# A change to a kernel

A Trainium2 kernel in raw Bass. Each change is traced through the code before it is run; then its result is given, and at the end why.

## The inputs

From the reference program:

~~~python
D_MODEL = 1024
BATCH = 1
SEQ = 256
DEPTH = 1
HEAD_DIM = 64
DIL_PAIRS = ((128, 1), (512, 4), (2048, 16))
DIL_HEADS_PER_GROUP = 4
DIL_HEADS = DIL_HEADS_PER_GROUP * len(DIL_PAIRS)
DIL_WIDTH = DIL_HEADS * HEAD_DIM
DIL_OUT_WIDTH = DIL_HEADS_PER_GROUP * HEAD_DIM
SWA_WINDOW = 128
SWA_Q_HEADS = 8
SWA_KV_HEADS = 2
SWA_Q_WIDTH = SWA_Q_HEADS * HEAD_DIM
SWA_KV_WIDTH = SWA_KV_HEADS * HEAD_DIM
ROPE_THETA = 500000.0
ROPE_DIM = HEAD_DIM // 4
D_FF = 4 * D_MODEL
BLOCK = 128
EPS = 1e-6
NEG = -1e30
IN_SIZES = (DIL_WIDTH, DIL_WIDTH, DIL_WIDTH, SWA_Q_WIDTH, SWA_KV_WIDTH, SWA_KV_WIDTH, D_MODEL, D_MODEL)
IN_WIDTH = sum(IN_SIZES)
DEPTH_2 = 2
MIX_WIDTH = D_MODEL
DIFF_WIDTH = MIX_WIDTH // 2
DIFF_HEADS = DIFF_WIDTH // (2 * HEAD_DIM)
SWA_WIDTH = MIX_WIDTH - DIFF_WIDTH
SWA_Q_HEADS_2 = SWA_WIDTH // HEAD_DIM
SWA_GROUP = SWA_Q_HEADS_2 // SWA_KV_HEADS
WINDOW = 128
D_FF_2 = ((8 * D_MODEL // 3 + 127) // 128) * 128
ROPE_THETA_2 = 10000.0
LN_EPS = 1e-5
def setup_inputs(seed=0):
    out = dict(first_inputs(seed))
    for name, value in second_inputs(seed + 1).items():
        if name != "x":
            out[name + "_2"] = value
    return out
def setup_inputs(seed=0):
    import zlib
    import numpy as np
    out = dict(_drawn_inputs(seed))
    spreads = {}
    factors = {'ln1_g': 8.0,
     'q_norm_a': 8.0,
     'k_norm_a': 8.0,
     'q_norm_b': 8.0,
     'k_norm_b': 8.0,
     'sinks': 64.0,
     'ln2_g': 9.488,
     'diff_lambda_2': 2.891,
     'diff_subln_g_2': 8.0,
     'swa_sink_2': 64.0}
    for name, (base, spread) in spreads.items():
        noise = np.random.default_rng([zlib.crc32(name.encode()), seed]).standard_normal(out[name].shape)
        drawn = base * np.exp(spread * noise) if base else spread * noise
        out[name] = __import__('jax').numpy.asarray(drawn.astype(out[name].dtype))
    for name, factor in factors.items():
        out[name] = (out[name] * factor).astype(out[name].dtype)
    return out
~~~

## The kernel

This version passes the check below. Parts that the changes do not touch are left out, as marked.

~~~python
import math
from contextlib import ExitStack
import numpy as np
import concourse.bass as bass
from concourse import mybir
P = 128
TOK = 256
TT = TOK // P
DM = 1024
KD = DM // P
HD = 64
N1 = 5120
# ... lines 13 to 15 left out
OA_W = DIL_SLOTS * HD
# ... lines 17 to 19 left out
FF2 = 2816
LAYERS = 2
KV = 2
# ... lines 23 to 35 left out
BW = 512
# ... lines 37 to 46 left out
NORMS = ((24, 0), (24, 0), (10, QB1), (10, QB1))
MLP_S = FF1 // BW
FFN_H = BW // 2
FFN_S = FF2 // FFN_H
P_SQ, P_SKV, P_DQ, P_DK, P_DV, P_ALL = 0, 2, 3, 5, 7, 9
U_BRANCH = 2 * S1
U_WOUT1 = U_BRANCH + 3
U_MLP = U_WOUT1 + 4
# ... lines 55 to 58 left out
L_UNITS = L_FFN2 + 3 * FFN_S
U_ALL = U_LAYER + LAYERS * L_UNITS
UNITS = 16
XT1 = 4
QK1_TILES, QK2_TILES = 17, 13
# ... lines 64 to 69 stand in the diff
TURN_DQ, TURN_DK, VALUES_0, VALUES_1, FIRST_OUT, HEADS_0 = 3, 7, 10, 14, 15, 21
ATT_HI = {0: 6, 2: 7, 4: 8, 6: 9, 9: 10, 12: 11, 15: 12, 17: 13, 19: 14}
ATT_LO = {0: (6, 0), 1: (6, 1), 2: (7, 0), 3: (7, 1), 4: (8, 0), 5: (8, 1), 8: (9, 0), 9: (9, 1), 11: (10, 0), 12: (10, 1),
          16: (11, 0), 17: (11, 1), 18: (12, 0), 19: (12, 1), 20: (13, 0), 21: (13, 1), 24: (14, 0)}
ATT_ROPES = {0: (P_DQ, 0), 2: (P_DQ, 1), 4: (P_DK, 0), 6: (P_DK, 1)}
def mlp_up(s):
# ... lines 76 to 81 stand in the diff
    return 3 * s + 4 if s < FFN_S - 1 else 3 * s + 2
FIRST_RING, RING = (0, 1, 2, 3, 4), (2, 3, 5, 6, 0, 1)
SLOT_OF = [FIRST_RING[u % 5] if u < U_MLP else RING[(u - U_MLP) % 6] for u in range(U_ALL)]
def earlier(u):
    return max((v for v in range(u) if SLOT_OF[v] == SLOT_OF[u]), default=None)
# ... lines 87 to 96 left out
AX = mybir.AxisListType
def build(nc, x, positions, ln1_g, w_in, q_norm_a, k_norm_a, q_norm_b, k_norm_b, sinks, w_branch_a,
# ... lines 99 to 106 left out
    w_up_r = w_up[0].rearrange("(k p) n -> p k n", p=P)
# ... lines 108 to 115 left out
    with ctx:
        def sb(name, shape, dt=F32, at=None):
            if at is None:
                return ctx.enter_context(nc.sbuf_tensor(name, shape, dt))
            return nc.alloc_sbuf_tensor_at(name, shape, dt, offset=at)
        def sem(name):
            return ctx.enter_context(nc.semaphore(name))
        KB = 1024
        little_at = 16512
        at_xres = 229312 - 194 * KB
        at_xt, at_ht, at_spare = at_xres + 8 * KB, at_xres + 24 * KB, at_xres + 32 * KB
# ... lines 127 to 129 left out
        at_tail = at_att + 45 * KB
        hi_at = [at_ring + 16 * KB * j for j in range(4)] + [at_ht, at_gates, at_tail]
        raw_at = [a + 8 * KB for a in hi_at]
        assert raw_at[4] == at_spare and at_tail + 16 * KB <= at_att + 62 * KB
        raw = [sb(f"raw{j}", [P, UB], at=a) for j, a in enumerate(raw_at)]
        wlo = [sb(f"wlo{j}", [P, UB], F32R, at=a) for j, a in enumerate(raw_at)]
        whi = [sb(f"whi{j}", [P, UB], F32R, at=a) for j, a in enumerate(hi_at)]
# ... lines 137 to 142 stand in the diff
        ln_b = sb("ln_b", [P, DM], at=at_ln + 4 * KB)
        rope = sb("rope", [P, 4, 8 * ROPE2], at=at_rope)
        gates = sb("gates", [P, TT, 2 * DM], at=at_gates)
        proj1 = sb("proj1", [P, TT, QKV1], at=at_att)
        qkt1 = sb("qkt1", [P, QK1_TILES, TOK], at=at_att + 24 * KB)
        ebuf1 = [sb(f"ebuf1_{j}", [P, 3 * TOK], at=at_att + (41 + 3 * j) * KB) for j in range(3)]
        ptb1 = [sb(f"ptb1_{j}", [P, 3 * TOK], at=at_att + (50 + 3 * j) * KB) for j in range(2)]
        square1 = sb("square1", [P, 2 * DIL_W], at=at_att + 56 * KB)
        oat_hi = sb("oat_hi", [P, TT, TOK], F32R, at=at_att + 56 * KB)
        oat_lo = sb("oat_lo", [P, TT, TOK], F32R, at=at_att + 58 * KB)
        normed = sb("normed", [P, TT, DM], at=at_att)
        squares = sb("squares", [P, TT, DM], at=at_att)
# ... lines 155 to 160 stand in the diff
        ptb2 = [sb(f"ptb2_{j}", [P, 2 * TOK], at=at_att + (38 + 2 * j) * KB) for j in range(2)]
        maps = sb("maps", [P, HALF, TOK], at=at_ln)
        cos2 = sb("cos2", [P, 2, TT, HD], at=at_att + 42 * KB)
        sin2 = sb("sin2", [P, 2, TT, HD], at=at_att + 43 * KB)
        ot_hi = sb("ot_hi", [P, KD, TOK], F32R, at=at_ht)
# ... lines 166 to 174 left out
        ident = little("ident", [P, P])
# ... lines 176 to 198 left out
        scratch = little("scratch", [P, 1])
# ... lines 200 to 216 left out
        ps = ctx.enter_context(nc.psum_tensor("ps", [P, 8, BW], F32))
# ... lines 218 to 226 left out
        lo_done = sem("lo_done")
        used = sem("used")
# ... lines 229 to 269 left out
        hid_act = sem("hid_act")
        hid_ready = sem("hid_ready")
        hid_tr = sem("hid_tr")
        branch_tile0 = sem("branch_tile0")
        ht_hi_done = sem("ht_hi_done")
        ht_lo_done = sem("ht_lo_done")
        res_ready = sem("res_ready")
        mean_ready = sem("mean_ready")
        var_ready = sem("var_ready")
# ... lines 279 to 284 stand in the diff
                sp.wait_ge(used, EARLIER[u] + 1)
            sp.dma_start(dst, src).then_inc(loaded[SLOT_OF[u]], 32)
        def rows_of(u, k=4):
            return raw[SLOT_OF[u]][:, :].rearrange("p (k n) -> p k n", k=k)
        def load_strip(sp, u, w, col):
            for j in range(2):
# ... lines 291 to 297 stand in the diff
                for c in range(2):
                    sp.dma_start(rows_of(u + j)[:, :, c * FFN_H:(c + 1) * FFN_H],
                                 w[:, 4 * j:4 * j + 4, c * FF2 + s * FFN_H:c * FF2 + (s + 1) * FFN_H]
                                 ).then_inc(loaded[SLOT_OF[u + j]], 16)
        def load_window_rows(sp, u, l, col):
            if EARLIER[u] is not None:
                sp.wait_ge(used, EARLIER[u] + 1)
            for r in range(KV):
                row = BW + r * 4 * HD
                sp.dma_start(rows_of(u)[r * HD:(r + 1) * HD, :, :],
                             w_out_2[l, row:row + 4 * HD, col:col + BW].rearrange("(g d) n -> d g n", d=HD)
                             ).then_inc(loaded[SLOT_OF[u]], 16)
# ... lines 310 to 328 left out
        def _(sp):
            sp.dma_start(xres[:, 0, :], x_r[:, 0, :]).then_inc(x_loaded[0], 16)
            sp.dma_start(g_rows[:, :], ln1_g[0, :].rearrange("(k p) -> k p", p=P)).then_inc(g_rows_loaded, 16)
            for u in range(2):
                sp.dma_start(rows_of(u)[:, 0:2, :], w_in_r[:, 4 * u:4 * u + 2, 0:BW]).then_inc(half_loaded[u], 16)
                sp.dma_start(rows_of(u)[:, 2:4, :], w_in_r[:, 4 * u + 2:4 * u + 4, 0:BW]).then_inc(loaded[SLOT_OF[u]], 32)
# ... lines 335 to 339 left out
                load_rows(sp, U_BRANCH + 1 + j, wb_r[:, 2 * j:2 * j + 2, :])
            for s in range(2):
                load_strip(sp, U_WOUT1 + 2 * s, w_out_r, s * BW)
            sp.dma_start(ln_g[:, :], ln2_g[0, :].partition_broadcast(P)).then_inc(g_loaded, 16)
# ... lines 344 to 350 stand in the diff
            for j in range(2):
                load_rows(sp, mlp_down(MLP_S - 1) + j, w_down_r[MLP_S - 1, :, 2 * j:2 * j + 2, :])
            for l in range(LAYERS):
# ... lines 354 to 365 left out
            for t in range(TT):
                for h in range(2):
                    cols = slice(h * BW, (h + 1) * BW)
                    sp.wait_ge(xt_src, 4 * (XT1 + XT1 * LAYERS) + 2 * t + h + 1)
                    sp.dma_start(out_r[:, t, cols], xres[:, t, cols]).then_inc(stored, 16)
            sp.wait_ge(stored, 32 * TT)
        def scaled_hi(act, u, blocks):
            j = SLOT_OF[u]
            for b in blocks:
                cols, k = slice(b * BW, (b + 1) * BW), 4 * (u % 2) + b
                m = act.activation(whi[j][:, cols], raw[j][:, cols], ACT.Copy, scale=g_cols[:, k:k + 1])
            return m
        def scaled_lo(dve, u, blocks):
            j = SLOT_OF[u]
            for b in blocks:
                cols, k = slice(b * BW, (b + 1) * BW), 4 * (u % 2) + b
# ... lines 382 to 384 left out
        def half_split_hi(act, u, h):
            act.wait_ge(half_loaded[u] if h == 0 else loaded[SLOT_OF[u]], 16 if h == 0 else 32)
            scaled_hi(act, u, (2 * h, 2 * h + 1)).then_inc(half_hi if h == 0 else hi_done, 1)
        def half_split_lo(dve, u, h):
            dve.wait_ge(half_hi if h == 0 else hi_done, u + 1)
            scaled_lo(dve, u, (2 * h, 2 * h + 1)).then_inc(half_lo if h == 0 else lo_done, 1)
        def split_hi(act, u):
            j = SLOT_OF[u]
            act.wait_ge(loaded[j], 32 * TURN[u])
            if u < U_BRANCH:
                scaled_hi(act, u, range(4)).then_inc(hi_done, 1)
                return
            act.activation(whi[j][:, :], raw[j][:, :], ACT.Copy).then_inc(hi_done, 1)
        def split_lo(dve, u):
            j = SLOT_OF[u]
            dve.wait_ge(hi_done, u + 1)
            if u < U_BRANCH:
                scaled_lo(dve, u, range(4)).then_inc(lo_done, 1)
                return
            dve.tensor_tensor(wlo[j][:, :], raw[j][:, :], whi[j][:, :].bitcast(F32), ALU.subtract).then_inc(lo_done, 1)
        def split_lo_half(dve, u, h):
            j, part = SLOT_OF[u], slice(h * UB // 2, (h + 1) * UB // 2)
            dve.wait_ge(hi_done, u + 1)
            if u < U_BRANCH:
                m = scaled_lo(dve, u, (2 * h, 2 * h + 1))
            else:
                m = dve.tensor_tensor(wlo[j][:, part], raw[j][:, part], whi[j][:, part].bitcast(F32), ALU.subtract)
            if h == 1:
                m.then_inc(lo_done, 1)
# ... lines 414 to 510 left out
        def read_strip(act, done, parts, banks, func, scale):
            act.wait_ge(used, done)
            for t in range(TT):
                for col, width, dst in parts:
                    src, d = ps[:, banks[t], col:col + width], dst(t)
                    if len(d.shape) == 3:
                        src = src.rearrange("p (g d) -> p g d", d=HD)
# ... lines 518 to 594 left out
        def layer_exps(act, l, f):
            act.wait_ge(top_ready, UNITS * (l + 1) + f + 1)
            i, e = f % 4, ebuf2[f % 3]
            for r in range(KV):
                if f < HALF:
                    n, src = TOK + 1, e[:, r, 0:TOK + 1]
                else:
                    n, src = TOK, layer_set(f)[:, r, 0:TOK]
                m = act.activation(e[:, r, 0:n], src, ACT.Exp, bias=ntop[:, i, r:r + 1], accum_out=den[:, i, r:r + 1])
            m.then_inc(e_ready, 1)
        def layer_read_pt(act, l, f):
# ... lines 606 to 608 left out
            else:
                act.activation(maps[:, f - HALF, :], ps[:, 6, 0:TOK], ACT.Copy).then_inc(pt_out, 1)
# ... lines 611 to 624 left out
        def layer_read_qk(act, l, e, bank, tile, m):
            act.wait_ge(qk_tr, QK1_BANKS + QK2_BANKS * l + e + 1)
            act.activation(qkt2[:, tile:tile + m, :], ps[:, bank, 0:m * TOK].rearrange("p (k n) -> p k n", k=m),
                           ACT.Copy).then_inc(qk_out, 1)
        def read_window_v(act, l, t):
            act.wait_ge(rope_read, 8 * l + 3 + t)
            act.activation(proj2[:, t, SV2:SV2 + KV * HD], ps[:, 6 + t, KV * HD:2 * KV * HD], ACT.Copy).then_inc(v_read, 1)
        def read_diff_v(act, l, u, t):
            if t == 0:
                act.wait_ge(dv_tile, l + 1)
            else:
                act.wait_ge(used, u + L_PROJ + P_ALL)
            act.activation(proj2[:, t, DV2:DV2 + BW], ps[:, t, :], ACT.Copy).then_inc(v_read, 1)
        def heads_act(act, n, t):
            act.wait_ge(xt_tr, 4 * n + 2 * t + 2)
            act.activation(ot_hi[:, 0:4, t * P:(t + 1) * P], ps[:, 2 + t, :].rearrange("p (k n) -> p k n", k=4),
                           ACT.Copy).then_inc(xt_hi_done, 2)
        def head_square(act, i):
            heads, col = NORMS[i]
            if i > 0:
                act.wait_ge(head_ss, i)
            act.drain()
            act.activation(square1[:, 0:heads * HD], proj1[:, i % 2, col:col + heads * HD], ACT.Square).then_inc(head_sq, 1)
        def rms_act(act, i, toks=range(TT)):
            for t in toks:
                if i > 0:
                    act.wait_ge(res_ready, t + 1)
                act.activation(normed[:, t, :], xres[:, t, :], ACT.Square,
                               accum_out=mv[:, t, 1:2]).then_inc(rms_sum, 1)
        def norm_act(act, q, t):
# ... lines 655 to 697 stand in the diff
            act.wait_ge(g_ready, 1)
            half_split_hi(act, 0, 0)
            xt_act(act, 0, toks=(0,), halves=(1,))
            half_split_hi(act, 0, 1)
# ... lines 702 to 746 left out
            xt_act(act, 2, toks=(1,))
            split_hi(act, U_WOUT1 + 3)
            split_hi(act, mlp_up(0))
            rms_act(act, 1, (0,))
            split_hi(act, mlp_up(0) + 1)
# ... lines 752 to 771 stand in the diff
            for l in range(LAYERS):
                u, g, n = U_LAYER + L_UNITS * l, MLP_S + 2 * FFN_S * l, XT1 * (l + 1)
                ffn_act(act, u, g, 2 * l, (u + L_PROJ, u + L_PROJ + 1))
                norm_act(act, 3 * l, 0)
# ... lines 776 to 822 left out
        def branch_b_dve(dve, t):
            tok = slice(t * P, (t + 1) * P)
# ... lines 825 to 827 left out
        def xt_dve(dve, n, tiles=KD, toks=range(TT), banks=XT_BANKS, halves=range(2)):
            for t in toks:
                for b in halves:
                    m = min(4, tiles - 4 * b)
                    ks, tok = slice(4 * b, 4 * b + m), slice(t * P, (t + 1) * P)
# ... lines 833 to 866 left out
        def read_out(dve, u):
            dve.wait_ge(o_ready, u + 1)
            o, (h, qt) = ps[:, 6, :], unit1(u)
            if u < HALF:
                cols = [h * HD]
            else:
                cols = [OA_W + (4 * r + h) * HD for r in range(KV)]
# ... lines 874 to 877 left out
        def rotate_out(dve, l, part, t, bank, ready):
            heads = 2 if part == P_SKV else 8
            col = {P_SQ: SQ2, P_SKV: SK2, P_DQ: 0, P_DK: DK2}[part]
# ... lines 881 to 899 left out
        def rope_tables2(dve):
            for j, scale in enumerate((SCALE, 1.0)):
                for h in range(2):
                    cols = slice(h * ROPE2, (h + 1) * ROPE2)
# ... lines 904 to 937 left out
        def layer_out_dve(dve, l, f):
            dve.wait_ge(o_act, UNITS * l + f + 1)
            g, t = window_unit(f)
            tok = slice(t * P, (t + 1) * P)
            dve.tensor_tensor(ot_lo[:, 4 + g, tok], ps[:, 7, 0:P], ot_hi[:, 4 + g, tok].bitcast(F32),
                              ALU.subtract).then_inc(o_out, 1)
        def sub_norm(dve, l, f):
# ... lines 945 to 948 left out
            if h == 3:
                dve.drain().then_inc(xt_src, 2)
        def heads_dve(dve, n, t):
            tok = slice(t * P, (t + 1) * P)
            dve.wait_ge(xt_hi_done, 4 * n + 2 * t + 2)
            dve.tensor_tensor(ot_lo[:, 0:4, tok], ps[:, 2 + t, :].rearrange("p (k n) -> p k n", k=4),
                              ot_hi[:, 0:4, tok].bitcast(F32), ALU.subtract).then_inc(xt_lo_done, 2)
        def sum_squares(dve, i):
            heads = NORMS[i][0]
            dve.wait_ge(head_sq, i + 1)
            dve.tensor_reduce(ssum[:, 0:heads], square1[:, 0:heads * HD].rearrange("p (h d) -> p h d", d=HD),
                              AX.X, ALU.add).then_inc(head_ss, 1)
        def norm_heads(dve, i):
            heads, col = NORMS[i]
# ... lines 963 to 966 left out
            dve.drain()
# ... lines 968 to 973 left out
            dve.drain()
# ... lines 975 to 979 left out
        def rms_dve(dve, i, toks=range(TT)):
            dve.wait_ge(g_loaded, 16)
            for t in toks:
                dve.wait_ge(rms_rstd, 2 * i + t + 1)
                for h in range(2):
# ... lines 985 to 1024 stand in the diff
                if t == h == 1:
                    dve.wait_ge(used, u + 1)
                elif t == 1 and not ffn:
                    dve.wait_ge(used, u)
                else:
                    dve.wait_ge(y_done, y + 2 * t + h + 1)
                dve.scalar_tensor_tensor(xs, src, (0.5 if ffn else 1.0) / ALPHA, xs, ALU.mult, ALU.add,
                                         accum_out=sums[:, t, h:h + 1])
            def mean(t):
                dve.drain()
                dve.tensor_scalar(nmean[:, t:t + 1], sums[:, t, 0:1], sums[:, t, 1:2], -1.0 / DM,
                                  ALU.add, ALU.mult).then_inc(mean_ready, 1)
                dve.drain()
            def centre(t):
                dve.scalar_tensor_tensor(cent[:, t, :], xres[:, t, :], nmean[:, t:t + 1], ln_g[:, :], ALU.add, ALU.mult)
            def scale(t):
                dve.drain()
                dve.wait_ge(lrs_ready, 2 * q + t + 1)
                for h in range(2):
                    cols = slice(h * BW, (h + 1) * BW)
                    dve.scalar_tensor_tensor(xres[:, t, cols], cent[:, t, cols], lrs[:, t:t + 1], ln_b[:, cols],
                                             ALU.mult, ALU.add).then_inc(xt_src, 1)
# ... lines 1047 to 1062 left out
        def angles(dve):
# ... lines 1064 to 1066 left out
            dve.drain()
# ... lines 1068 to 1104 left out
        def _(dve):
# ... lines 1106 to 1150 left out
            dve.drain().then_inc(xt_src, 8)
            dve.wait_ge(gate_half, S1 - S1_GATES)
            dve.wait_ge(used, U_BRANCH + 1)
# ... lines 1154 to 1158 left out
            for t in range(TT):
                if t == 0:
                    dve.wait_ge(branch_tile0, 1)
                else:
                    split_lo(dve, U_WOUT1 + 1)
                    xt_dve(dve, 2, toks=(0,))
                    dve.wait_ge(used, U_BRANCH + 3)
                dve.tensor_tensor(mix_b[:, t, :], ps[:, 4 + 2 * t:6 + 2 * t, :].rearrange("p b n -> p (b n)"),
                                  gates[:, t, DM:2 * DM], ALU.mult)
                dve.drain()
                dve.tensor_tensor(mixed[:, t, :], mixed[:, t, :], mix_b[:, t, :], ALU.add).then_inc(xt_src, 2)
# ... lines 1170 to 1172 left out
            def add_branches(t, h, done):
                cols = slice(h * BW, (h + 1) * BW)
                if done is not None:
                    dve.wait_ge(*done)
# ... lines 1177 to 1180 left out
            add_branches(0, 1, (y_done, 1)).then_inc(res_ready, 1)
            rms_dve(dve, 1, (0,))
            split_lo(dve, mlp_up(0) + 1)
            add_branches(1, 1, (used, U_WOUT1 + 4)).then_inc(res_ready, 1)
            xt_dve(dve, 3, toks=(0,))
# ... lines 1186 to 1205 stand in the diff
                for h in range(2):
                    cols = slice(h * BW, (h + 1) * BW)
                    if t == h == 1:
                        dve.wait_ge(used, U_LAYER)
                    else:
                        dve.wait_ge(y_done, 1 + 2 * t + h + 1)
                    dve.tensor_tensor(xres[:, t, cols], xres[:, t, cols], ps[:, 4 + 2 * t + h, :],
                                      ALU.add).then_inc(xt_src, 1)
# ... lines 1214 to 1251 left out
        def tile_mm(pe, hi, lo, k, u, b, t, bank, start, stop, width=BW):
            o, tok = ps[:, bank, 0:width], slice(t * P, (t + 1) * P)
            pe.matmul(o, hi[:, k, tok], block_of(whi, u, b, width), start=start, stop=False)
            pe.matmul(o, hi[:, k, tok], block_of(wlo, u, b, width), start=False, stop=False)
            return pe.matmul(o, lo[:, k, tok], block_of(whi, u, b, width), start=False, stop=stop)
# ... lines 1257 to 1272 left out
        def xt_half_pe(pe, n, t, b, src, tiles=KD, banks=XT_BANKS):
# ... lines 1274 to 1280 left out
        def first_tile(pe, n, u, t, bank, before_last=None):
            o, tok = ps[:, bank, :], slice(t * P, (t + 1) * P)
# ... lines 1283 to 1298 left out
        def pairs_of_first_tile(pe, q, what):
            o, tok, u = ps[:, 0, :], slice(0, P), q // 2
# ... lines 1301 to 1328 left out
        def first_strip(pe, n, src, u, turned=1, banks=XT_BANKS, tile=None):
# ... lines 1330 to 1509 left out
        def strip_piece(pe, l, u, p):
# ... lines 1511 to 1518 left out
            if t == 0 and k % 4 == 0:
                pe.wait_ge(lo_done, v + k // 4 + 1)
            m = tile_mm(pe, xt_hi, xt_lo, k, v + k // 4, k % 4, t, t, k == 0, k == KD - 1)
            if t == 1 and k % 4 == 3:
                m.then_inc(used, 1)
            if t == 0 and k == KD - 1:
                m.then_inc(dv_tile if part == 2 else rope_tile, 1)
        def wout_piece(pe, l, v, h, k0, t, k, start):
# ... lines 1527 to 1532 left out
            if t == k == 0:
                pe.wait_ge(lo_done, v + 1)
            m = tile_mm(pe, ot_hi, ot_lo, k0 + k, v, k, t, 4 * h + t, start and k == 0, not start and k == 3)
            if t == 1 and k == 3:
                m.then_inc(used, 1)
            return m
        def heads_pe(pe, n, t, l):
            pe.wait_ge(xt_src, 4 * n + 2 * t + 2)
            pe.wait_ge(e_ready, UNITS * (l + 2) - 1)
# ... lines 1542 to 1572 stand in the diff
                        for t in range(TT):
                            m = down_tile(pe, u, k, h, t, first and i == k == 0, False, 2 * i + k, par)
                m.then_inc(used, 1)
        def ffn_pe(pe, u, g, f, n, late=None, banks=XT_BANKS):
# ... lines 1577 to 1599 stand in the diff
            for t in range(TT):
# ... lines 1601 to 1618 stand in the diff
            for _ in range(12):
                pe.transpose(ps[:, 3, 0:P], ident[:, :], ident[:, :])
            pe.wait_ge(g_rows_loaded, 16)
            pe.transpose(ps[:, 0, 0:KD], g_rows[:, :], ident[0:KD, 0:KD]).then_inc(g_turned, 1)
# ... lines 1623 to 1665 left out
            for t in range(TT):
                pe.wait_ge(xt_lo_done, 6 + 2 * t)
                for j in range(2):
                    u = U_BRANCH + 1 + j
                    if t == 0:
                        pe.wait_ge(lo_done, u + 1)
# ... lines 1672 to 1677 left out
                    if t == 1:
                        m.then_inc(used, 1)
                    if t == 1 and j == 0:
                        for b in range(2):
                            xt_half_pe(pe, 2, 0, b, mixed)
                if t == 0:
                    m.then_inc(branch_tile0, 1)
            first_strip(pe, 2, mixed, U_WOUT1, 2)
# ... lines 1686 to 1699 stand in the diff
                            xt_half_pe(pe, XT1, 0, 0, xres)
                        m = down_tile(pe, mlp_down(e) + k // 2, k % 2, h, t, False, k == 3, k, e % 2)
                        if t == h == 1 and k % 2 == 1:
                            m.then_inc(used, 1)
                    if t == 0 or h == 0:
                        m.then_inc(y_done, 1)
            for l in range(LAYERS):
# ... lines 1707 to 1710 left out
                pe.wait_ge(lo_done, v + 1)
                for t in range(TT):
                    for k in range(KD):
                        m = tile_mm(pe, xt_hi, xt_lo, k, v, k, t, 6 + t, k == 0, k == KD - 1, 2 * KV * HD)
                    m.then_inc(rope_tile if t == 0 else used, 1)
# ... lines 1716 to 1775 left out
~~~

## The check

Each version is built for the chip and then run in the instruction-level simulator with its race detector on. The run must end, and the outputs must be finite and agree with the reference within bounds. A version can fail by a data race, a semaphore race, a deadlock, NaN or inf, wrong values, a read of memory that it has not written, or a refusal by the build. The simulator fills memory that was never written with NaN and refuses most reads of bytes that still belong to an earlier tile.

## Change 1, to the kernel above

~~~diff
--- before.py
+++ after.py
@@ -64,6 +64,8 @@
 QK1_BANKS, QK2_BANKS = 9, 7
 HALF = UNITS // 2
 XT_BANKS, XT_BANKS_MIX = (4, 5, 6, 7), (6, 7, 2, 3)
+UP_BANKS = (2, 0)
+HID_BANKS = (4, 5)
 SET_TURNS = ("sq", "sk", 0, 1, 2, 3, "dq", 4, 5, 6, 7, "dk", 8, 9, 10, 11, 12, 13, 14, 15)
 FILL_BEFORE, FILL = 8, (4,) * 6 + (2,) * 9 + (1, 1) + (2,) * 6
 STEPS = len(FILL)
@@ -76,6 +78,12 @@
     return U_MLP + (4 * s - 2 if s else 0)
 def mlp_down(s):
     return U_MLP + (4 * s + 4 if s < MLP_S - 1 else 4 * s + 2)
+def up_index(g):
+    return g - 1 if g < MLP_S else g - 2 - (g - MLP_S) // FFN_S
+def hid_acts(g):
+    return 2 * g if g < 2 else 2 * (g - MLP_S + 1)
+def hid_turns(g):
+    return 0 if g == 0 else 2 * (1 + (g - MLP_S) // FFN_S)
 def ffn_up(s):
     return 3 * s - 1 if s else 0
 def ffn_down(s):
@@ -137,6 +145,7 @@
         xres = sb("xres", [P, TT, DM], at=at_xres)
         xt_hi = sb("xt_hi", [P, KD, TOK], F32R, at=at_xt)
         xt_lo = sb("xt_lo", [P, KD, TOK], F32R, at=at_xt + 8 * KB)
+        xt_both = sb("xt_both", [P, 2, KD, TOK], F32R, at=at_xt)
         ht_hi = [sb(f"ht_hi{j}", [P, BW // P, TOK], F32R, at=a) for j, a in enumerate((at_ht, at_spare))]
         ht_lo = [sb(f"ht_lo{j}", [P, BW // P, TOK], F32R, at=a + 4 * KB) for j, a in enumerate((at_ht, at_spare))]
         ln_g = sb("ln_g", [P, DM], at=at_ln)
@@ -155,6 +164,8 @@
         cent = sb("cent", [P, TT, DM], at=at_att + 16 * KB)
         hid_a = sb("hid_a", [P, TT, BW], at=at_att + 8 * KB)
         hid_b = sb("hid_b", [P, TT, BW], at=at_att + 12 * KB)
+        hidden4 = hid_b[:, :, :].rearrange("p j (k n) -> p (j k) n", n=TOK)
+        hidden2 = hidden4[:, 2:4, :]
         proj2 = sb("proj2", [P, TT, N2], at=at_att)
         qkt2 = sb("qkt2", [P, QK2_TILES, TOK], at=at_att + 18 * KB)
         ebuf2 = [sb(f"ebuf2_{j}", [P, 2, TOK + 8], at=at_att + 31 * KB + 2112 * j) for j in range(3)]
@@ -279,6 +290,7 @@
         lrs_ready = sem("lrs_ready")
         stored = sem("stored")
         up_tile = sem("up_tile")
+        up_read = sem("up_read")
         y_done = sem("y_done")
         def load(sp, u, dst, src):
             if EARLIER[u] is not None:
@@ -291,7 +303,13 @@
                 load(sp, u + j, rows_of(u + j), w[:, 4 * j:4 * j + 4, col:col + BW])
         def load_rows(sp, u, src):
             load(sp, u, rows_of(u, 2), src)
+        def load_columns(sp, u, w, col):
+            load(sp, u, rows_of(u, KD), w[:, :, col:col + BW // 2])
         def load_ffn_in(sp, u, w, s):
+            if s > 0:
+                for c in range(2):
+                    load_columns(sp, u + c, w, c * FF2 + s * FFN_H)
+                return
             for j in range(2):
                 if EARLIER[u + j] is not None:
                     sp.wait_ge(used, EARLIER[u + j] + 1)
@@ -344,7 +362,11 @@
             for s in range(MLP_S):
                 if s == 1:
                     sp.wait_ge(xt_src, 12)
-                load_strip(sp, mlp_up(s), w_up_r, s * BW)
+                if s == 0:
+                    load_strip(sp, mlp_up(s), w_up_r, s * BW)
+                else:
+                    for j in range(2):
+                        load_columns(sp, mlp_up(s) + j, w_up_r, s * BW + j * BW // 2)
                 if s > 0:
                     for j in range(2):
                         load_rows(sp, mlp_down(s - 1) + j, w_down_r[s - 1, :, 2 * j:2 * j + 2, :])
@@ -655,43 +677,45 @@
             act.wait_ge(mean_ready, 2 * q + t + 1)
             act.activation(squares[:, t, :], xres[:, t, :], ACT.Square, bias=nmean[:, t:t + 1],
                            accum_out=mv[:, t, 1:2]).then_inc(var_ready, 1)
-        def hidden_act(act, g, u, par, ffn, early=None, toks=range(TT)):
+        def hidden_act(act, g, u, ffn):
             w = FFN_H if ffn else BW
-            for t in toks:
-                if early is not None and t == 0:
-                    act.wait_ge(up_tile, early)
-                else:
-                    act.wait_ge(used, u + 1)
-                act.activation(hid_a[:, t, 0:w], ps[:, 2 * par + t, 0:w], ACT.Silu if ffn else ACT.Relu).then_inc(hid_act, 1)
-        def ht_act(act, g, par, ffn, toks=range(TT)):
+            for t in range(TT):
+                act.wait_ge(used, u + 1)
+                act.activation(hid_a[:, t, 0:w], ps[:, t, 0:w], ACT.Silu if ffn else ACT.Relu).then_inc(hid_act, 1)
+        def ht_act(act, g, ffn):
             k = (FFN_H if ffn else BW) // P
-            for t in toks:
-                act.wait_ge(hid_tr, 2 * g + t + 1)
-                act.activation(ht_hi[par][:, 0:k, t * P:(t + 1) * P], ps[:, 2 * par + t, 0:k * P].rearrange("p (k n) -> p k n", k=k),
+            for t in range(TT):
+                act.wait_ge(hid_tr, hid_turns(g) + t + 1)
+                act.activation(ht_hi[0][:, 0:k, t * P:(t + 1) * P],
+                               ps[:, HID_BANKS[t], 0:k * P].rearrange("p (k n) -> p k n", k=k),
                                ACT.Copy).then_inc(ht_hi_done, 1)
+        def gate_act(act, g):
+            act.wait_ge(up_read, 2 * up_index(g) + 1)
+            act.activation(hid_b[:, 0, :], hid_a[:, 0, :], ACT.Silu).then_inc(hid_act, 2)
         def ffn_act(act, u, g, f, after):
-            def chunk(s):
-                hidden_act(act, g + s, u + ffn_up(s) + 1, s % 2, True)
+            for j in range(2):
+                split_hi(act, u + ffn_up(1) + j)
+            act.activation(scratch[:, :], ident[:, 0:1], ACT.Silu)
+            hidden_act(act, g, u + ffn_up(0) + 1, True)
+            split_hi(act, u + ffn_down(0))
+            ht_act(act, g, True)
+            for s in range(1, FFN_S - 1):
+                split_hi(act, u + ffn_up(s + 1))
+                gate_act(act, g + s)
+                split_hi(act, u + ffn_up(s + 1) + 1)
                 split_hi(act, u + ffn_down(s))
-                ht_act(act, g + s, s % 2, True)
-            for s in range(FFN_S - 1):
-                if s > 0:
-                    chunk(s - 1)
-                for j in range(2):
-                    split_hi(act, u + ffn_up(s + 1) + j)
-                if s == 0:
-                    act.activation(scratch[:, :], ident[:, 0:1], ACT.Silu)
-            chunk(FFN_S - 2)
+                act.wait_ge(hid_ready, 2 * (g + s) + 2)
+                act.activation(ht_hi[s % 2][:, 0:2, :], hidden2, ACT.Copy).then_inc(ht_hi_done, 2)
             e = FFN_S - 1
             split_hi(act, u + ffn_down(e))
+            gate_act(act, g + e)
             for v in after[:1]:
                 split_hi(act, v)
-            hidden_act(act, g + e, u + ffn_up(e) + 1, e % 2, True, f + 1, (0,))
+            for k in range(2):
+                act.wait_ge(hid_ready, 2 * (g + e) + k + 1)
+                act.activation(ht_hi[e % 2][:, k, :], hidden2[:, k, :], ACT.Copy).then_inc(ht_hi_done, 1)
             for v in after[1:]:
                 split_hi(act, v)
-            ht_act(act, g + e, e % 2, True, (0,))
-            hidden_act(act, g + e, u + ffn_up(e) + 1, e % 2, True, f + 1, (1,))
-            ht_act(act, g + e, e % 2, True, (1,))
         @block.scalar
         def _(act):
             xt_act(act, 0, toks=(0,), halves=(0,))
@@ -752,20 +776,21 @@
             xt_act(act, 3, toks=(0,))
             rms_act(act, 1, (1,))
             xt_act(act, 3, toks=(1,))
-            for s in range(MLP_S):
-                if s > 0:
-                    hidden_act(act, s - 1, mlp_up(s - 1) + 1, 1 - s % 2, False)
-                    split_hi(act, mlp_down(s - 1))
-                    ht_act(act, s - 1, 1 - s % 2, False)
-                    split_hi(act, mlp_down(s - 1) + 1)
-                if s < MLP_S - 1:
-                    for j in range(2):
+            for j in range(2):
+                split_hi(act, mlp_up(1) + j)
+            hidden_act(act, 0, mlp_up(0) + 1, False)
+            split_hi(act, mlp_down(0))
+            ht_act(act, 0, False)
+            split_hi(act, mlp_down(0) + 1)
+            for s in range(1, MLP_S):
+                for j in range(2):
+                    if s < MLP_S - 1:
                         split_hi(act, mlp_up(s + 1) + j)
-            e = MLP_S - 1
-            hidden_act(act, e, mlp_up(e) + 1, e % 2, False)
-            split_hi(act, mlp_down(e))
-            ht_act(act, e, e % 2, False)
-            split_hi(act, mlp_down(e) + 1)
+                    act.wait_ge(hid_ready, 2 * s + j + 1)
+                    act.activation(ht_hi[s % 2][:, 2 * j:2 * j + 2, :], hidden4[:, 2 * j:2 * j + 2, :],
+                                   ACT.Copy).then_inc(ht_hi_done, 1)
+                for j in range(2):
+                    split_hi(act, mlp_down(s) + j)
             for j in range(2):
                 split_hi(act, U_LAYER + j)
             xt_act(act, XT1)
@@ -985,40 +1010,69 @@
                     cols = slice(h * BW, (h + 1) * BW)
                     dve.scalar_tensor_tensor(normed[:, t, cols], xres[:, t, cols], lrs[:, t:t + 1], ln_g[:, cols],
                                              ALU.mult, ALU.mult).then_inc(xt_src, 1)
-        def hidden_dve(dve, g, par, ffn, toks=range(TT)):
+        def hidden_dve(dve, g, ffn):
             w = FFN_H if ffn else BW
-            for t in toks:
-                dve.wait_ge(hid_act, 2 * g + t + 1)
-                other = ps[:, 2 * par + t, w:2 * w] if ffn else hid_a[:, t, 0:w]
+            for t in range(TT):
+                dve.wait_ge(hid_act, hid_acts(g) + t + 1)
+                other = ps[:, t, w:2 * w] if ffn else hid_a[:, t, 0:w]
                 dve.tensor_tensor(hid_b[:, t, 0:w], hid_a[:, t, 0:w], other, ALU.mult).then_inc(hid_ready, 1)
-        def ht_dve(dve, g, par, ffn, toks=range(TT)):
+        def ht_dve(dve, g, ffn):
             k = (FFN_H if ffn else BW) // P
-            for t in toks:
+            for t in range(TT):
                 tok = slice(t * P, (t + 1) * P)
                 dve.wait_ge(ht_hi_done, 2 * g + t + 1)
-                dve.tensor_tensor(ht_lo[par][:, 0:k, tok], ps[:, 2 * par + t, 0:k * P].rearrange("p (k n) -> p k n", k=k),
-                                  ht_hi[par][:, 0:k, tok].bitcast(F32), ALU.subtract).then_inc(ht_lo_done, 1)
+                dve.tensor_tensor(ht_lo[0][:, 0:k, tok], ps[:, HID_BANKS[t], 0:k * P].rearrange("p (k n) -> p k n", k=k),
+                                  ht_hi[0][:, 0:k, tok].bitcast(F32), ALU.subtract).then_inc(ht_lo_done, 1)
+        def up_sum(dve, j, k, n):
+            b = UP_BANKS[j] + k
+            return dve.tensor_reduce(hid_a[:, j, k * TOK:(k + n) * TOK].rearrange("p (k n) -> p k n", k=n),
+                                     ps[:, b:b + n, :].rearrange("p k (j n) -> p k n j", j=2), AX.X, ALU.add)
+        def ht_rest(dve, g, par, k, n, src, done, by):
+            dve.wait_ge(ht_hi_done, 2 * g + done)
+            dve.tensor_tensor(ht_lo[par][:, k:k + n, :], src, ht_hi[par][:, k:k + n, :].bitcast(F32),
+                              ALU.subtract).then_inc(ht_lo_done, by)
         def ffn_dve(dve, u, g, after):
-            def chunk(s):
-                hidden_dve(dve, g + s, s % 2, True)
+            for j in range(2):
+                split_lo(dve, u + ffn_up(1) + j)
+            hidden_dve(dve, g, True)
+            split_lo(dve, u + ffn_down(0))
+            ht_dve(dve, g, True)
+            for s in range(1, FFN_S - 1):
+                split_lo(dve, u + ffn_up(s + 1))
+                dve.wait_ge(used, u + ffn_up(s) + 1)
+                up_sum(dve, 0, 0, 2).then_inc(up_read, 1)
+                split_lo(dve, u + ffn_up(s + 1) + 1)
+                dve.wait_ge(used, u + ffn_up(s) + 2)
+                up_sum(dve, 1, 0, 2).then_inc(up_read, 1)
+                dve.drain()
+                dve.wait_ge(hid_act, hid_acts(g + s) + 2)
+                dve.tensor_tensor(hid_b[:, 1, :], hid_a[:, 1, :], hid_b[:, 0, :], ALU.mult).then_inc(hid_ready, 2)
                 split_lo(dve, u + ffn_down(s))
-                ht_dve(dve, g + s, s % 2, True)
-            for s in range(FFN_S - 1):
-                if s > 0:
-                    chunk(s - 1)
-                for j in range(2):
-                    split_lo(dve, u + ffn_up(s + 1) + j)
-            chunk(FFN_S - 2)
+                ht_rest(dve, g + s, s % 2, 0, 2, hidden2, 2, 2)
             e = FFN_S - 1
+            dve.wait_ge(used, u + ffn_up(e) + 1)
+            up_sum(dve, 0, 0, 2).then_inc(up_read, 1)
             split_lo(dve, u + ffn_down(e))
+            for k in range(2):
+                cols = slice(k * TOK, (k + 1) * TOK)
+                if k == 0:
+                    dve.wait_ge(up_tile, g // FFN_S + 1)
+                else:
+                    dve.wait_ge(used, u + ffn_up(e) + 2)
+                m = up_sum(dve, 1, k, 1)
+                if k == 1:
+                    m.then_inc(up_read, 1)
+                dve.drain()
+                dve.wait_ge(hid_act, hid_acts(g + e) + 2)
+                dve.tensor_tensor(hid_b[:, 1, cols], hid_a[:, 1, cols], hid_b[:, 0, cols], ALU.mult).then_inc(hid_ready, 1)
+                if k == 1:
+                    for v in after[:1]:
+                        split_lo_half(dve, v, 0)
+                ht_rest(dve, g + e, e % 2, k, 1, hidden2[:, k:k + 1, :], k + 1, 1)
             for v in after[:1]:
-                split_lo(dve, v)
-            hidden_dve(dve, g + e, e % 2, True, (0,))
+                split_lo_half(dve, v, 1)
             for v in after[1:]:
                 split_lo(dve, v)
-            ht_dve(dve, g + e, e % 2, True, (0,))
-            hidden_dve(dve, g + e, e % 2, True, (1,))
-            ht_dve(dve, g + e, e % 2, True, (1,))
         def norm_dve(dve, q, n, y, u, ffn, last=False):
             def add(t, h):
                 xs, src = xres[:, t, h * BW:(h + 1) * BW], ps[:, 4 + 2 * t + h if ffn else 4 * h + t, :]
@@ -1186,20 +1240,27 @@
             rms_dve(dve, 1, (1,))
             xt_dve(dve, 3, toks=(1,))
             rope_tables2(dve)
-            for s in range(MLP_S):
-                if s > 0:
-                    hidden_dve(dve, s - 1, 1 - s % 2, False)
-                    split_lo(dve, mlp_down(s - 1))
-                    ht_dve(dve, s - 1, 1 - s % 2, False)
-                    split_lo(dve, mlp_down(s - 1) + 1)
-                if s < MLP_S - 1:
-                    for j in range(2):
+            for j in range(2):
+                split_lo(dve, mlp_up(1) + j)
+            hidden_dve(dve, 0, False)
+            split_lo(dve, mlp_down(0))
+            ht_dve(dve, 0, False)
+            split_lo(dve, mlp_down(0) + 1)
+            for s in range(1, MLP_S):
+                for j in range(2):
+                    if s < MLP_S - 1:
                         split_lo(dve, mlp_up(s + 1) + j)
-            e = MLP_S - 1
-            hidden_dve(dve, e, e % 2, False)
-            split_lo(dve, mlp_down(e))
-            ht_dve(dve, e, e % 2, False)
-            split_lo(dve, mlp_down(e) + 1)
+                    dve.wait_ge(used, mlp_up(s) + j + 1)
+                    up_sum(dve, j, 0, 2).then_inc(up_read, 1)
+                    dve.drain()
+                    dve.scalar_tensor_tensor(hid_b[:, j, :], hid_a[:, j, :], 0.0, hid_a[:, j, :],
+                                             ALU.max, ALU.mult).then_inc(hid_ready, 1)
+                    if j == 1:
+                        split_lo(dve, mlp_down(s))
+                    if j == 1 or s == MLP_S - 1:
+                        for i in range(j + 1) if s < MLP_S - 1 else (j,):
+                            ht_rest(dve, s, s % 2, 2 * i, 2, hidden4[:, 2 * i:2 * i + 2, :], i + 1, 1)
+                split_lo(dve, mlp_down(s) + 1)
             for j in range(2):
                 split_lo(dve, U_LAYER + j)
             for t in range(TT):
@@ -1542,31 +1603,37 @@
             for k in range(4):
                 m = pe.transpose(ps[:, 2 + t, k * P:(k + 1) * P], proj2[:, t, k * P:(k + 1) * P], ident[:, :])
             m.then_inc(xt_tr, 2)
-        def hid_tile_pe(pe, g, par, t, ffn):
+        def hid_tile_pe(pe, g, t, ffn):
             pe.wait_ge(hid_ready, 2 * g + t + 1)
             for k in range((FFN_H if ffn else BW) // P):
-                m = pe.transpose(ps[:, 2 * par + t, k * P:(k + 1) * P], hid_b[:, t, k * P:(k + 1) * P], ident[:, :])
+                m = pe.transpose(ps[:, HID_BANKS[t], k * P:(k + 1) * P], hid_b[:, t, k * P:(k + 1) * P], ident[:, :])
             m.then_inc(hid_tr, 1)
-        def hid_tr_pe(pe, g, par, ffn):
-            for t in range(TT):
-                hid_tile_pe(pe, g, par, t, ffn)
-        def up_chunk(pe, u, par, between=None, at=None):
-            for k in range(KD):
-                if k % 4 == 0:
-                    pe.wait_ge(lo_done, u + k // 4 + 1)
-                for t in range(TT):
-                    m = tile_mm(pe, xt_hi, xt_lo, k, u + k // 4, k % 4, t, 2 * par + t, k == 0, k == KD - 1)
-                if k % 4 == 3:
-                    m.then_inc(used, 1)
-                if k == at:
-                    between()
+        def up_unit(pe, u, j, k):
+            o = ps[:, UP_BANKS[j] + k, :]
+            pe.wait_ge(lo_done, u + 1)
+            for b in range(KD):
+                cols = slice(b * BW // 2 + k * P, b * BW // 2 + (k + 1) * P)
+                pe.matmul(o.rearrange("p (j n) -> p j n", j=2), whi[SLOT_OF[u]][:, cols], xt_both[:, :, b, :],
+                          start=b == 0, stop=False)
+                m = pe.matmul(o[:, 0:TOK], wlo[SLOT_OF[u]][:, cols], xt_hi[:, b, :], start=False, stop=b == KD - 1)
+            return m
+        def up_chunk(pe, u, g, first=None, tile=False):
+            for j in range(2):
+                for k in range(2):
+                    if first is not None and j == 1:
+                        hid_tile_pe(pe, g - 1, k, first)
+                    elif k == 0 and up_index(g) > 0:
+                        pe.wait_ge(up_read, 2 * up_index(g) - 1 + j)
+                    m = up_unit(pe, u + j, j, k)
+                    if k == 1:
+                        m.then_inc(used, 1)
+                    elif tile and j == 1:
+                        m.then_inc(up_tile, 1)
         def down_tile(pe, u, k, h, t, first, last, kh, par):
             return tile_mm(pe, ht_hi[par], ht_lo[par], kh, u, 2 * k + h, t, 4 + 2 * t + h, first, last)
-        def down(pe, units, g, par, first=False, between=None):
+        def down(pe, units, g, par, first=False):
             pe.wait_ge(ht_lo_done, 2 * g + 2)
             for i, u in enumerate(units):
-                if i == 1 and between is not None:
-                    between()
                 pe.wait_ge(lo_done, u + 1)
                 for k in range(2):
                     for h in range(2):
@@ -1577,23 +1644,10 @@
             e = FFN_S - 1
             first_strip(pe, n, xres, u, banks=banks)
             for s in range(1, e):
-                up_chunk(pe, u + ffn_up(s), s % 2, lambda: hid_tr_pe(pe, g + s - 1, 1 - s % 2, True), 5 if s == 1 else 1)
+                up_chunk(pe, u + ffn_up(s), g + s, True if s == 1 else None)
                 down(pe, (u + ffn_down(s - 1),), g + s - 1, 1 - s % 2, s == 1)
-            v, par = u + ffn_up(e), e % 2
-            pe.wait_ge(lo_done, v + 1)
-            for k in range(4):
-                for t in range(TT):
-                    m = tile_mm(pe, xt_hi, xt_lo, k, v, k, t, 2 * par + t, k == 0, False)
-                if k == 1:
-                    hid_tr_pe(pe, g + e - 1, 1 - par, True)
-            m.then_inc(used, 1)
-            pe.wait_ge(lo_done, v + 2)
-            for t in range(TT):
-                for k in range(4, KD):
-                    m = tile_mm(pe, xt_hi, xt_lo, k, v + 1, k - 4, t, 2 * par + t, False, k == KD - 1)
-                    if t == 1 and k == 6:
-                        hid_tile_pe(pe, g + e, par, 0, True)
-                m.then_inc(up_tile if t == 0 else used, 1)
+            par = e % 2
+            up_chunk(pe, u + ffn_up(e), g + e, tile=True)
             before, end = u + ffn_down(e - 1), u + ffn_down(e)
             pe.wait_ge(lo_done, before + 1)
             pe.wait_ge(ht_lo_done, 2 * (g + e - 1) + 2)
@@ -1601,18 +1655,22 @@
                 for k in range(2):
                     for h in range(2):
                         m = down_tile(pe, before, k, h, t, False, False, k, 1 - par)
-                if t == 0:
-                    hid_tile_pe(pe, g + e, par, 1, True)
-                    pe.wait_ge(lo_done, end + 1)
-                else:
+                if t == 1:
                     m.then_inc(used, 1)
-                pe.wait_ge(ht_lo_done, 2 * (g + e) + t + 1)
-                for h in range(2):
-                    for k in range(2):
-                        if t == h == k == 1 and late is not None:
-                            late()
+                    for h in range(2):
+                        for k in range(2):
+                            if h == k == 1 and late is not None:
+                                late()
+                            m = down_tile(pe, end, k, h, t, False, k == 1, k, par)
+                        m.then_inc(used if h == 1 else y_done, 1)
+                    continue
+                pe.wait_ge(lo_done, end + 1)
+                for k in range(2):
+                    pe.wait_ge(ht_lo_done, 2 * (g + e) + k + 1)
+                    for h in range(2):
                         m = down_tile(pe, end, k, h, t, False, k == 1, k, par)
-                    m.then_inc(used if t == h == 1 else y_done, 1)
+                        if k == 1:
+                            m.then_inc(y_done, 1)
         @block.tensor
         def _(pe):
             pe.wait_ge(ident_ready, 1)
@@ -1686,14 +1744,13 @@
             tiles_strip(pe, U_WOUT1 + 2, 2, lambda: xt_half_pe(pe, 3, 0, 0, normed))
             first_strip(pe, 3, normed, mlp_up(0))
             for s in range(1, MLP_S):
-                up_chunk(pe, mlp_up(s), s % 2, lambda: hid_tr_pe(pe, s - 1, 1 - s % 2, False), 2)
-                down(pe, (mlp_down(s - 1), mlp_down(s - 1) + 1), s - 1, 1 - s % 2, s == 1,
-                     (lambda: hid_tr_pe(pe, s, s % 2, False)) if s == MLP_S - 1 else None)
+                up_chunk(pe, mlp_up(s), s, False if s == 1 else None)
+                down(pe, (mlp_down(s - 1), mlp_down(s - 1) + 1), s - 1, 1 - s % 2, s == 1)
             e = MLP_S - 1
             for j in range(2):
                 pe.wait_ge(lo_done, mlp_down(e) + j + 1)
             for t in range(TT):
-                pe.wait_ge(ht_lo_done, 2 * e + t + 1)
+                pe.wait_ge(ht_lo_done, 2 * e + 2)
                 for h in range(2):
                     for k in range(4):
                         if t == h == 1 and k == 3:
~~~

### Trace

1. Inventory in diff order.
   - Constants: UP_BANKS (2,0), HID_BANKS (4,5); count helpers `up_index`, `hid_acts`, `hid_turns`.
   - Views: `xt_both` over xt_hi/xt_lo; `hidden4`/`hidden2` over hid_b. New semaphore `up_read`.
   - SP: `load_columns` for strips s>0, [P,8,256] per unit.
   - ACT: `hidden_act`/`ht_act` only for chunk 0; `gate_act` and SBUF copies into ht_hi for later chunks; splits reordered.
   - DVE: `up_sum` (two PSUM halves into hid_a), `ht_rest`; last FFN chunk in pieces, `split_lo_half` for after[0].
   - PE: `up_unit`/`up_chunk` with weights stationary; transposes only for chunk 0; new last-chunk down order.

2. Views. xt_hi is 8*256*4 = 8192 bytes at at_xt, and xt_lo starts 8 KB later. `xt_both` [2,8,256] is 16384 bytes, so index 0 is hi, 1 is lo, ending at at_ht. `hidden4` merges j (stride 512) and k (stride 256) into four blocks of 256; `hidden2` is hid_b[:, 1, :]. All bytes have the old owners' writers.

3. Arithmetic of `up_unit`. Weight row b sits at b*256 in a 2048-element unit, because `rows_of(u, KD)` gives [8,256]; cols = 256b+128k. The last slice ends at 1792+256 = 2048. Output partition p is hidden feature 128k+p, and the free halves hold whi·xt_hi and whi·xt_lo. The second matmul adds wlo·xt_hi to half 0. `up_sum` adds the halves: the same three products as `tile_mm`. The first matmul starts all 512 columns, one bank, so no column keeps stale bits. Half 1 never sees stop=True; does that matter? The Trainium skill's PSUM page says last_mm behaves like 0x0 and that a synchronised partial read is allowed, so the hardware result stands.

4. Operands. Moving is [P,2,256] = 512 columns, stationary is 128 wide, both F32R. `up_sum` input is p,k,n,j, one PSUM tensor with three free dims; output is fp32 SBUF [P,n,256]. No GpSimd touches PSUM. These are legal.

5. Feature order. MLP unit j loads col s*512+j*256, so its blocks are chunks 2j and 2j+1, matching `hidden4[:, 2*j:2*j+2]` and down's index 2i+k. FFN unit 0 is the gate and unit 1 the up part at FF2+256s; the product silu(gate)*up goes to hid_b[:,1]. MLP computes max(x,0)*x, the old relu squared. Chunk 0 keeps the old row loading, which first_strip's old layout needs (`if s > 0` and `if s == 0`).

6. Counts. `load` adds 32 from one DMA, equal to the old 16+16. up_index: g=1→0, 7→6, 9→7, 18→16, 20→17. PE at g=9, j=0 waits 13; seven MLP chunks gave 14. At g=20 it waits 33 of 34. hid_acts: g=8→2, so waits 3 and 4; g=9→4, waits 6 after gate_act adds 2; g=19→24, after 2+2+20 = 24. hid_turns: 0, 2, 4, 6 for g=0, 8, 19, 30. ACT passes g = MLP_S+22l, so FFNs begin at 8, 19, 30, 41; `g // FFN_S + 1` is 1, 2, 3, 4, one up_tile each. Is g=41 right? 41//11+1 = 4, yes.

7. PSUM banks on chunk 1. j=0 writes banks 2,3; j=1 writes 0,1, still holding chunk 0. With `first` set the up_read wait is skipped there: does anything protect bank 0? `hid_tile_pe` waits hid_ready 2(g-1)+k+1, raised by hidden_dve after ACT and DVE both read bank k. Bank k is free when `up_unit(u+1, 1, k)` starts. The transposes go to banks 4,5, whose earlier contents had to be read before the first strip was done. `down` first writes 4..7 after ht_lo_done 2g+2, so ht_dve has left them. Parts of first_strip are left out, but the strip as a whole needs all of xt.

8. Banks on later chunks. Before j, k=0, PE waits up_read ≥ 2·idx-1+j, meaning the previous chunk's sum j is finished. For idx=1: 1 then 2. In the last FFN chunk, up_tile fires after bank 0, and DVE reads only bank 0 while PE fills bank 1; `used` covers bank 1. Next users of banks 0..3 come after ht_lo_done for that chunk. No collision arises.

9. hid_a and hid_b hazards. Gate writes hid_b[:,0,:] at s=1: do PE transposes still read it, since they run at j=1 after unit 0's used? ACT ran ht_act first, waiting both hid_tr counts, which closes it. DVE writes hid_b[:,1] after ht_dve, also behind both. On later trips the ACT copy ends before `ht_rest` passes ht_hi_done, so the next product cannot overwrite it. up_sum 0 rewrites hid_a[:,0] only after the previous hid_act wait. Each up_sum → product read has `dve.drain()` between; ht_rest's own-engine read follows hid_ready→ACT→ht_hi_done. Proj2 later overlays these bytes, but PE's ht_lo_done wait precedes the counts that DVE and ACT wait for before they write it.

10. ht buffers. Chunk s writes ht[s%2], read by down(s-2). The copy depends on used of up(s), or up_tile, and PE issues up_chunk(s) after down(s-2). Matmuls complete in order, as the skill's TensorE page has it. Ordered.

11. Deadlock, MLP. Unit order on ACT and DVE for trip s is 4s+2, 4s+3, 4s+4, 4s+5, ending 28,29 at s=6 then 30,31. Slot predecessors for s = 2 to 6: up(s+1) needs down(s-2), already before up_chunk(s) on PE; down(s) needs up(s); at the ends up(2) needs up(0) and down(7) needs down(5). ACT's copy j needs only DVE's product j; DVE's `split_lo(mlp_down(s))` needs a split ACT makes after both copies, whose products are already out. At s=7 DVE does (0,) then (1,), so each piece is made once.

12. Deadlock, FFN. Order 2,3,4, then 3s+2, 3s+3, 3s+4, last 32, 33, 34. s=9: 29,30,31. For s = 2 to 9 the predecessors of up(s+1) are up(s-1), and of down(s) down(s-2), and that of down(10) is up(9), all earlier on PE. ACT gate waits up_read from DVE, which precedes DVE's next split; DVE's hid_act wait follows. Last: DVE's half split of 33 waits a hi split that ACT issues before its copies. `split_lo_half` raises lo_done only at h=1, so 33's count comes after 32 and before 34.

13. Last down. t=0 does k outer with waits ht_lo_done +1, +2; y_done rises for h=0,1 at k=1, then t=1,h=0 adds the third; used follows at h=1. Block before raises used at t=1 first. The three y_done increments and their bank order match the old code. t=1 needs no further wait, as t=0 took both.

14. Weighing. No fault was met. The riskiest access is `up_unit` overwriting banks 0,1 in chunk 1, closed by `pe.wait_ge(hid_ready, 2 * g + t + 1)`. Residual doubt: the half group left without a stop flag, and the omitted first_strip lines. The forecast is a pass.

Verdict before the run: it passes the check (chance of passing: 85 in 100).

### Result

The version read memory that it had not written, or went out of bounds.

~~~text
RuntimeError: Attempt to read data for sbuf tensor xt_both_73 (id: 30) accessed memory that's potentially conflicting with
  - xt_hi_71 (line 128, 
~~~

## Trying a fix

The message says that a read made through `xt_both_73` touched bytes that may conflict with `xt_hi_71`; its text is cut after "line 128,". The change set this off with the line `xt_both = sb("xt_both", [P, 2, KD, TOK], F32R, at=at_xt)`, a third tensor laid over `xt_hi` and `xt_lo`. The splits of x are written under the two old names, and `up_unit` streams `xt_both[:, :, b, :]`, a name that nothing printed ever writes. The bytes still belong to the old tensors, so the arithmetic of addresses alone does not make the read legal. A repair has to give writes and reads one owner. Allocating only `xt_both` and making the old names slices of it reaches every user, left-out ones included. `hidden4` and `hidden2` are already views of `hid_b` and need nothing.

~~~diff
--- before.py
+++ after.py
@@ -144,7 +144,7 @@
         whi = [sb(f"whi{j}", [P, UB], F32R, at=a) for j, a in enumerate(hi_at)]
         xres = sb("xres", [P, TT, DM], at=at_xres)
-        xt_hi = sb("xt_hi", [P, KD, TOK], F32R, at=at_xt)
-        xt_lo = sb("xt_lo", [P, KD, TOK], F32R, at=at_xt + 8 * KB)
         xt_both = sb("xt_both", [P, 2, KD, TOK], F32R, at=at_xt)
+        xt_hi = xt_both[:, 0, :, :]
+        xt_lo = xt_both[:, 1, :, :]
         ht_hi = [sb(f"ht_hi{j}", [P, BW // P, TOK], F32R, at=a) for j, a in enumerate((at_ht, at_spare))]
         ht_lo = [sb(f"ht_lo{j}", [P, BW // P, TOK], F32R, at=a + 4 * KB) for j, a in enumerate((at_ht, at_spare))]
~~~

Both halves are now written and read as one tensor of 16 KB at the same address, so the refused read has an owner that wrote it. Each slice keeps the shape [P, KD, TOK] and the same bytes, and no count moves. Two risks remain: a left-out line may need `xt_hi` to be a tensor and not a slice, and the run may now meet a later fault, such as the half group without a stop flag. A pass is the likelier end. Chance of passing: 82 in 100.

The patched version passed the check.

The run confirms that the refusal is gone and that neither named risk failed the check; the patched version was not run on a chip. The patch only quiets the check: addresses, instructions and order stay as they were. It gives up nothing of the change. "The splits of x are written under the two old names" rests on the left-out bodies of `xt_act` and `xt_dve`, so it is likely, not printed. No other printed place needs mending.

## Why change 1 failed

The deciding rule comes from the check's statement: most reads of bytes that still belong to an earlier tile are refused, even where the addresses are right. Before the change `tile_mm` read `hi[:, k, tok]` and `lo[:, k, tok]`, so each half was read under its own name. By the code only the checker objects: the same bytes are read, and PE issues `first_strip`, which already consumes those activations, before any `up_unit`. No chip run shows this.

The trace in hindsight. Step 2 went wrong. It worked out the overlay correctly and then closed with "All bytes have the old owners' writers." That sentence names the very condition that the check refuses and takes it for a reason to pass: it assumed that equal addresses suffice. Listing the writers of `xt_both` in the printed diff gives none, beside one read in `up_unit`, which would have shown the refusal. The contrast was in the same diff: `hidden4` and `hidden2` are views of `hid_b`, not new allocations. Step 1 had already blurred it by listing `xt_both` among the views, although its line calls `sb` and so makes a tensor of its own. Step 4 called the operands of `up_unit` legal by shape and type alone, though the moving operand `xt_both[:, :, b, :]` is the read that the check refused. Step 14's "No fault was met" and its forecast of a pass rested on that.

Two smaller slips change nothing. Step 6 lists four `hid_turns` values for g up to 30 but omits 8 for g=41. Step 7 says ACT and DVE both read bank k before `hid_ready`; in the MLP, DVE reads only `hid_a`. Step 14 ranked bank reuse as the riskiest access and passed over the new handle. Its doubt about the half group without a stop flag did not come true in the check: the patched version keeps that group and passes.

To carry over. When a change allocates a new named tensor over bytes that are still in use, check that those bytes are written through that same tensor, or through a view of it, before it is read. For a combined operand, one allocation with the parts taken as views of it is one way to meet this.
